# A change to a kernel

A Trainium2 kernel in raw Bass. Each change is traced through the code before it is run; then its result is given, and at the end why.

## The inputs

From the reference program:

~~~python
D_MODEL = 1024
BATCH = 1
SEQ = 128
DEPTH = 1
DEC_BATCH = 1
DEC_SEQ = 512
PAST_LEN = 128
F32 = jnp.float32
GRID_W = 64
D_MIX = 512
A_HEADS = 8
A_HD = 64
A_LORA_W = 64
A_LORA_A = 64
A_LORA_G = 128
B_HEADS = 8
B_HD = 64
WIN_R = 8
WIN_C = 16
C_GROUP = 16
C_GROUPS = D_MIX // C_GROUP
C_STATE = 64
N_EXPERTS = 64
TOP_K = 8
N_GROUPS = 8
TOPK_GROUPS = 4
D_EXPERT = 128
D_SHARED = 128
ROUTED_SCALE = 2.5
LN_EPS = 1e-5
GN_EPS = 64e-5
NEG = -1e30
Q_BLOCK = 128
DN_ALPHA = (2 * DEPTH) ** 0.25
DN_BETA = (8 * DEPTH) ** -0.25
A_COLS = 3 * D_MIX + 2 * A_LORA_W + 2 * A_LORA_A + A_LORA_G
IN_COLS = A_COLS + 3 * D_MIX + D_MIX + 3 * D_MODEL
kernel_name = 'hybrid_rwkv7_natten_s5_moe_diffusion_step'
~~~

The reference program's inputs, by name, type and shape:

~~~text
x_prompt: float32 [1, 128, 1024]
x_sample: float32 [1, 512, 1024]
c: float32 [1, 1024]
cache_na_k: float32 [1, 1, 8, 128, 64]
cache_na_v: float32 [1, 1, 8, 128, 64]
state_rwkv: float32 [1, 1, 2, 8, 64, 64]
state_s5_re: float32 [1, 1, 2, 32, 64]
state_s5_im: float32 [1, 1, 2, 32, 64]
c_ctx: float32 [1024]
w_ada: float32 [1, 1024, 6144]
b_ada: float32 [1, 6144]
w_in: float32 [1, 1024, 7040]
rwkv_mu: float32 [1, 1920]
rwkv_w0: float32 [1, 2, 512]
rwkv_w2: float32 [1, 2, 64, 512]
rwkv_a0: float32 [1, 2, 512]
rwkv_a2: float32 [1, 2, 64, 512]
rwkv_g2: float32 [1, 128, 512]
rwkv_kk: float32 [1, 512]
rwkv_ka: float32 [1, 512]
rwkv_rk: float32 [1, 512]
rwkv_gn_g: float32 [1, 512]
rwkv_gn_b: float32 [1, 512]
na_rpb: float32 [1, 8, 15, 31]
s5_a_re: float32 [1, 2, 32, 64]
s5_a_im: float32 [1, 2, 32, 64]
s5_log_dt: float32 [1, 2, 32]
s5_b_re: float32 [1, 32, 64, 16]
s5_b_im: float32 [1, 32, 64, 16]
s5_c_re: float32 [1, 32, 16, 64]
s5_c_im: float32 [1, 32, 16, 64]
s5_d: float32 [1, 512]
s5_w_glu: float32 [1, 512, 512]
s5_b_glu: float32 [1, 512]
w_branch: float32 [1, 3, 512, 1024]
w_out: float32 [1, 1024, 1024]
ln1_g: float32 [1, 1024]
ln1_b: float32 [1, 1024]
router_w: float32 [1, 1024, 64]
router_bias: float32 [1, 64]
exp_w_gate: float32 [1, 64, 1024, 128]
exp_w_up: float32 [1, 64, 1024, 128]
exp_w_down: float32 [1, 64, 128, 1024]
sh_w_gate: float32 [1, 1024, 128]
sh_w_up: float32 [1, 1024, 128]
sh_w_down: float32 [1, 128, 1024]
ln2_g: float32 [1, 1024]
ln2_b: float32 [1, 1024]
~~~

## The kernel

This version passes the check below. Parts that the changes do not touch are left out, as marked.

~~~python
import itertools
from contextlib import ExitStack
import concourse.bass as bass
from concourse import mybir
from concourse.alu_op_type import AluOpType as ALU
F32 = mybir.dt.float32
F32R = mybir.dt.float32r
I32 = mybir.dt.int32
U32 = mybir.dt.uint32
ACT = mybir.ActivationFunctionType
AX = mybir.AxisListType
ds = bass.ds
P = 128
D = 1024
KT = D // P
TS, TP = 512, 128
N = TS + TP
NT = N // P
MIX = 512
MT = MIX // P
HEADS, HD = 8, 64
ACOLS = 3 * MIX + 2 * 64 + 2 * 64 + 128
RT = ACOLS // P
QCOL, KCOL, VCOL, UCOL, GCOL = ACOLS, ACOLS + MIX, ACOLS + 2 * MIX, ACOLS + 3 * MIX, ACOLS + 4 * MIX
GRID_W, WIN_C, WIN_R = 64, 16, 8
GRID_H = TS // GRID_W
NDR, NDC = 2 * WIN_R - 1, 2 * WIN_C - 1
# ... lines 28 to 30 left out
E_N, E_F, TOPK = 64, 128, 8
EGROUPS, TOPG = 8, 4
# ... lines 33 to 41 left out
class Chain:
    def __init__(self, eng, sem, base=0):
        self.eng, self.sem, self.base, self.n = eng, sem, base, 0
    def __call__(self, ins):
        self.n += 1
        ins.then_inc(self.sem, 1)
        self.eng.wait_ge(self.sem, self.base + self.n)
class Mem:
    pass
def sems(nc, m, names):
    new = [nc.alloc_semaphore(name) for name in names.split()]
    m.phase_sems += new
    return new
def clear_sems(nc, m):
    nc.clear_and_free_semaphores(m.phase_sems)
    m.phase_sems = []
    nc.all_engine_barrier()
# ... lines 59 to 63 left out
G_N, G_CH, G_ST = 32, 16, 64
GP = G_N // 2
CH = 8
# ... lines 67 to 92 left out
def s5_cmul(eng, link, out_re, out_im, xr, xi, yr, yi, t, negate_im=False):
# ... lines 94 to 106 left out
def front_phase(nc, m, a):
    with ExitStack() as ctx:
        def sb(name, shape, dt=F32):
            return ctx.enter_context(nc.sbuf_tensor(name, shape, dt))
        def pb(name, shape):
            return ctx.enter_context(nc.psum_tensor(name, shape, F32))
# ... lines 113 to 123 left out
        ps_s, ps_p = pb("ps_s", [P, 2, 512]), pb("ps_p", [P, 2, 512])
# ... lines 125 to 128 left out
        def s5b(name, shape):
            return s5c.enter_context(nc.sbuf_tensor(name, shape, F32))
# ... lines 131 to 144 left out
        early = yc[:].rearrange("p k n -> p (k n)")
# ... lines 146 to 162 left out
        part = sb("ad_part", [P, 2, 2, 2 * P])
# ... lines 164 to 211 left out
        with nc.Block() as block:
# ... lines 213 to 311 left out
            def _(pool):
# ... lines 313 to 357 left out
                first, second = table(0), table(1)
# ... lines 359 to 377 left out
            def _(pe):
# ... lines 379 to 418 left out
                def local(i, d, j4):
# ... lines 420 to 422 left out
                    for j in range(4):
                        jj = 4 * j4 + j
                        for c in range(2):
                            for e in range(2):
                                pr = slice(e * G_ST, (e + 1) * G_ST)
# ... lines 428 to 440 left out
                def lora_mm(n):
                    kind, f, d = lora(n)
                    wt, tile = (w2, LW_T) if kind == 0 else (a2, LA_T)
                    pr = slice(d * HD, (d + 1) * HD)
# ... lines 445 to 662 left out
            def _(dve):
# ... lines 664 to 749 left out
                first, second = table(0), table(1)
# ... lines 751 to 875 left out
def s5_scan(nc, m, a):
    NSL = 2 * NC
    with ExitStack() as ctx:
        def sb(name, shape):
            return ctx.enter_context(nc.sbuf_tensor(name, shape, F32))
# ... lines 881 to 884 left out
        vt = sb("s5_vta", [P, 2, 2, GP, CH, G_CH])
# ... lines 886 to 890 left out
        def pb(name, shape):
            return ctx.enter_context(nc.psum_tensor(name, shape, F32))
# ... lines 893 to 896 left out
        ps_g = pb("ps_5g", [P, 2, 512])
# ... lines 898 to 902 left out
        gs = sb("s5_gs", [P, 2, N])
# ... lines 904 to 909 left out
            def _(sp):
                for c in range(2):
                    for d in range(2):
                        sp.dma_start(atT[:, c, d].rearrange("p j q -> p (j q)"), m.at_dram[c, d]).then_inc(at_land[2 * c + d], 16)
                for t in range(GATE_RING):
                    gate_weights(nc, m, a, sp, t)
                sp.dma_start(tt_sb[:].rearrange("p g q -> p (g q)"), m.tt_dram).then_inc(m.s_lt, 16)
                for c in range(2):
                    for d in range(2):
                        sp.dma_start(vt[:, c, d].rearrange("p j t h -> p (j t h)"), m.vt_dram[c, d]).then_inc(m.s_lt, 16)
                for t in range(GT_S5):
                    sp.wait_ge(m.g5_mm, t + 1)
                    gate_weights(nc, m, a, sp, t + GATE_RING)
                    sp.wait_ge(m.g5_sg, t + 1)
                    sp.dma_start(m.g_dram[t], gs[:, t % 2]).then_inc(g5_out[t % 2], 16)
                for b in range(2):
                    sp.wait_ge(g5_out[b], 16 * (GT_S5 // 2))
# ... lines 927 to 1020 left out
        with nc.Block() as block:
            @block.sync
            def _(sp):
                sp.dma_start(glu_w, a["s5_w_glu"].rearrange("(k p) n -> p k n", p=P)).then_inc(m.s_glu_w, 16)
                for f in range(MT):
                    sp.wait_ge(m.s_yc5, f + 1)
                    sp.dma_start(m.y_dram[2, :, f], yc[:, f]).then_inc(m.s_sp5, 16)
            @block.gpsimd
            def _(pool):
                pool.wait_ge(m.s_fin_sb, 1)
                pool.dma_start(a["new_s5_re"].rearrange("d (j e) p -> (d j) (e p)", e=2), finT[0:32, :]).then_inc(m.s_out5, 16)
                pool.dma_start(a["new_s5_im"].rearrange("d (j e) p -> (d j) (e p)", e=2), finT[32:64, :]).then_inc(m.s_out5, 16)
                pool.wait_ge(m.s_out5, 32)
            @block.tensor
            def _(pe):
                nc.tensor.transpose(ps_g[0:G_ST, 0, 0:P], fin[:].rearrange("p c d j -> p (c d j)"), m.ident[:]).then_inc(m.s_fin_mm, 1)
                pe.wait_ge(m.s_lt, 80)
                def outputs(j4):
# ... lines 1039 to 1045 left out
                    for j in range(4):
                        for d in range(2):
                            for c in range(2):
                                for e in range(2):
                                    pr = slice(e * G_ST, (e + 1) * G_ST)
# ... lines 1051 to 1055 left out
                def turned(f):
                    pe.wait_ge(m.s_y5_sb, f + 1)
                    pe.wait_ge(m.s_wt_sb, f + 1)
                    if f:
                        pe.wait_ge(m.s_f5_sb, 2 * f)
                    for t in range(CH):
                        last = nc.tensor.transpose(ps_u[:, t // 4, t % 4, 0:NC], ut[0:NC, f, t * P:(t + 1) * P],
                                                   m.ident[0:NC, 0:NC])
                    last.then_inc(m.s_f5_mm, 1)
# ... lines 1065 to 1084 left out
            def _(dve):
                V = nc.vector
                dve.wait_ge(m.s_fin_mm, 1)
                V.tensor_copy(finT, ps_g[0:G_ST, 0, 0:P]).then_inc(m.s_fin_sb, 1)
# ... lines 1089 to 1109 left out
            def _(act):
                def evict(j4):
                    act.wait_ge(m.s_y5_mm, 2 * j4 + 2)
                    nc.scalar.activation(by_token(j4, 1), y_out(j4, 1), ACT.Identity).then_inc(m.s_wt_sb, 1)
# ... lines 1114 to 1129 left out
GT = 3 * D // P
RF_PAD = 7552
GT_S5 = 8
GATE_RING = 3
def gate_weights(nc, m, a, eng, t):
    eng.dma_start(m.g_w[:, t % GATE_RING], a["w_in_t"][:, :, GCOL + t * P:GCOL + (t + 1) * P]).then_inc(m.g_land[t % GATE_RING], 16)
FILL_START = "GGGGAGGGGA"
FILL_GRAM, FILL_LAST, FILL_TURNED, FILL_MID, FILL_LEVEL = "GA", "G", "AG", "GA", "A"
FILL_RHS, FILL_SOLVE, FILL_STATE, FILL_NEXT = "G", "G", "GA", "GA"
def rwkv_phase(nc, m, a):
    with ExitStack() as ctx:
        def sb(name, shape):
            return ctx.enter_context(nc.sbuf_tensor(name, shape, F32))
        m.vt = m.yc[:].rearrange("p k n -> p (k n)").rearrange("p (t c) -> p t c", t=NT)
        m.yo = sb("yo", [P, NT, MIX])
        m.lg = sb("lg", [P, N])
# ... lines 1146 to 1152 stand in the diff
    def __call__(self, pattern):
        for x in pattern:
            next(self.turn[x], None)
    def rest(self):
        self("AG" * (2 * NT))
def gate_lane(nc, m, a, ctx):
    hT, w, land, WR = m.hT, m.g_w, m.g_land, GATE_RING
    gs = ctx.enter_context(nc.sbuf_tensor("gt_s", [P, 2, N], F32))
    ps_s = ctx.enter_context(nc.psum_tensor("ps_gs", [P, 512], F32))
    ps_p = ctx.enter_context(nc.psum_tensor("ps_gp", [P, 512], F32))
    m.b_mm, m.b_sg, m.b_o0, m.b_o1 = sems(nc, m, "b_mm b_sg b_o0 b_o1")
# ... lines 1164 to 1168 left out
    def store(eng, t):
        eng.wait_ge(m.b_sg, t - GT_S5 + 1)
        eng.dma_start(m.g_dram[t], gs[:, t % 2]).then_inc(out[t % 2], 16)
# ... lines 1172 to 1183 left out
    def pe_lane(pe):
        for t in range(GT_S5, GT):
            pe.wait_ge(land[t % WR], 16 * (t // WR + 1))
# ... lines 1187 to 1195 left out
    def act_lane(act):
        for t in range(GT_S5, GT):
# ... lines 1198 to 1203 left out
            nc.scalar.activation(gs[:, t % 2, TS:N], ps_p[:, 0:TP], ACT.Sigmoid).then_inc(m.b_sg, 1)
# ... lines 1205 to 1209 left out
        last = mm(out[b], l[:, b], r, start=start, stop=stop)
    return last
def attention_lane(nc, m, a, ctx):
# ... lines 1213 to 1215 left out
    def sb(name, shape):
        return ctx.enter_context(nc.sbuf_tensor(name, shape, F32))
# ... lines 1218 to 1229 left out
    rpb_dram = nc.dram_tensor("rpb_dram", [HEADS * NDR, 127], F32)
    (m.n_ck, m.n_cv, m.n_rpb, m.n_rp0, m.n_rp, m.n_rpw, m.n_rev, m.n_lo, m.n_msk, m.n_tlo, m.n_thi, m.n_in0, m.n_in1,
     m.n_ck_mm, m.n_ckT, m.n_sc, m.n_lk, m.n_st, m.n_ex, m.n_tr, m.n_pA, m.n_pD, m.n_pv, m.n_o, m.n_rc, m.n_yt, m.n_yz,
     m.n_w0, m.n_w1) = sems(
        nc, m, "n_ck n_cv n_rpb n_rp0 n_rp n_rpw n_rev n_lo n_msk n_tlo n_thi n_in0 n_in1 n_ck_mm n_ckT n_sc n_lk n_st n_ex "
        "n_tr n_pA n_pD n_pv n_o n_rc n_yt n_yz n_w0 n_w1")
    land, wrote = [m.n_in0, m.n_in1], [m.n_w0, m.n_w1]
# ... lines 1237 to 1240 left out
    def pair_in(eng, q):
# ... lines 1242 to 1244 left out
        eng.dma_start(zq[:, b], m.z_dram[q]).then_inc(land[b], 16)
        eng.dma_start(zk[:, b], m.z_dram[MT + q]).then_inc(land[b], 16)
        eng.dma_start(zv[:, b], m.zv_dram[:, :, q * P:(q + 1) * P].rearrange("t p c -> p t c")).then_inc(land[b], 16)
    def sp_lane(sp):
# ... lines 1249 to 1252 left out
        for h in heads():
            for o in range(HSLOTS):
# ... lines 1255 to 1257 left out
                if h + 1 < HEADS:
                    if o == 4:
# ... lines 1260 to 1262 left out
                        src = bass.AP(rpb_dram, (h + 1) * NDR * 127, [[1, GRID_W], [127, NDR], [1, GRID_W]])
# ... lines 1264 to 1358 left out
        V = nc.vector
# ... lines 1360 to 1401 left out
    def act_lane(act):
        A = nc.scalar.activation
# ... lines 1404 to 1410 left out
        for h in range(HEADS):
            for i in range(NT):
# ... lines 1413 to 1423 left out
                if i < QT:
# ... lines 1425 to 1427 left out
                    A(pT[:, 0:TS], ps_x[:], ACT.Identity).then_inc(m.n_pA, 1)
# ... lines 1429 to 1431 left out
def rwkv_units(nc, m, a):
    STEPS = TS // P
    UNITS = 2 * (STEPS + 1)
    LJ = LEVELS - 1
    with ExitStack() as ctx:
        def sb(name, shape):
            return ctx.enter_context(nc.sbuf_tensor(name, shape, F32))
# ... lines 1439 to 1458 left out
        (m.c_vt, m.c_sg, m.c_ab, m.c_in, m.c_one, m.c_cs, m.c_d, m.c_ex, m.c_stage, m.c_gr, m.c_L, m.c_gd, m.c_y1, m.c_xd, m.c_x1, m.c_lj, m.c_g,
         m.c_gsb, m.c_yg, m.c_xg, m.c_yup, m.c_xup, m.c_kb_mm, m.c_kb, m.c_bo_mm, m.c_bo, m.c_stz, m.c_sts, m.c_rh_mm,
         m.c_rh, m.c_u_mm, m.c_un, m.c_y_mm, m.c_y, m.c_s_mm, m.c_s, m.c_st, m.c_sum, m.c_mu, m.c_yc, m.c_sq, m.c_sqs,
         m.c_var, m.c_pow, m.c_nrm, m.c_gn) = sems(
# ... lines 1463 to 1478 left out
        with nc.Block() as block:
            @block.sync
            def _(sp):
# ... lines 1482 to 1492 left out
                sp.wait_ge(m.s_sp5, 16 * MT)
                sp.dma_start(m.vt[:], m.vtok_dram.rearrange("t p c -> p t c")).then_inc(m.c_vt, 16)
                sp.dma_start(m.lg[:], m.lg_dram).then_inc(m.c_vt, 16)
                for n in range(UNITS):
                    fill(FILL_GRAM + FILL_LAST + FILL_TURNED + 5 * FILL_MID + 4 * FILL_LEVEL)
                    if n + 2 < UNITS:
                        load(n + 2)
                    if n == 1:
                        sp.dma_start(m.g2w[:], a["rwkv_g2"]).then_inc(m.f_w, 16)
                        sp.dma_start(m.gng[:], a["rwkv_gn_g"].partition_broadcast(P)).then_inc(m.f_gn, 16)
# ... lines 1503 to 1508 stand in the diff
                fill = Lane(t_pe(pe), g_pe(pe))
                fill(FILL_START)
                for n in range(UNITS):
                    d = n % 2
                    pe.wait_ge(m.c_ab, n + 1)
                    r_, a_, k_, b_ = rh[:, d], ah[:, d], kh[:], bh[:]
                    rows, cols = coupling(d)
                    if n:
                        pe.wait_ge(m.c_un, n)
                        pe.wait_ge(m.c_s, n)
# ... lines 1519 to 1562 left out
                    for j in range(LJ):
# ... lines 1564 to 1595 left out
                        for g in range(2):
# ... lines 1597 to 1606 left out
                            for q in range(MT):
                                if j == LJ - 1:
                                    yg = mm(bank[g][cols, q, 0:HD], xi[rows, g, q, :], gg[rows, g, q, :], start=True, stop=True)
                                else:
                                    for own, other in ((half[0], half[1]), (half[1], half[0])):
                                        yg = mm(bank[g][own, q, 0:HD], xi[other, g, q, :], gg[other, g, q, :], start=True, stop=True)
                                    for b in half:
                                        xg = mm(bank[2 + g][b, q, 0:HD], gg[b, g, q, :], xi[b, g, q, :], start=True, stop=True)
# ... lines 1615 to 1757 left out
            def _(act):
# ... lines 1759 to 1780 left out
                for n in range(UNITS):
# ... lines 1782 to 1791 left out
                    for b, out in ((2, ktok), (3, btok)):
                        act.wait_ge(m.c_kb_mm, n * 2 + b - 1)
                        A(out[:], bank[b][:].rearrange("p q c -> p (q c)"), ACT.Identity).then_inc(m.c_kb, 1)
                    fill(FILL_TURNED[1])
                    for j in range(LJ):
                        for g in range(2):
# ... lines 1798 to 1800 left out
                            A(gg[b, g], bank[g][b, :, 0:HD], ACT.Identity).then_inc(m.c_gsb, 1)
                        if j == LJ - 1:
                            for e in range(2):
                                act.wait_ge(m.c_rh_mm, n * 2 + 2)
                                A(rhs[:, e], bank[2 + e][:, :, 0:HD], ACT.Identity).then_inc(m.c_rh, 1)
# ... lines 1806 to 1814 left out
                    A(un[:], u_ps, ACT.Identity, scale=-1.0).then_inc(m.c_un, 1)
# ... lines 1816 to 1818 left out
                    for e in range(2):
                        act.wait_ge(m.c_y_mm, n * 2 + e + 1)
                        A(ys[:, e:HEADS:2, :], bank[2 + e][:, :, 0:HD], ACT.Identity).then_inc(m.c_y, 1)
# ... lines 1822 to 1825 left out
            def _(pool):
                G = nc.gpsimd
                fill = Lane(t_pool(pool), iter(()))
                def hats(n):
# ... lines 1830 to 1834 left out
                    if n >= 2:
                        pool.wait_ge(m.c_s_mm, n - 1)
# ... lines 1837 to 1841 left out
                def centre(n):
                    pool.wait_ge(m.c_mu, n + 1)
                    G.tensor_tensor(ys[:], ys[:], mv[:, 1].unsqueeze(2).to_broadcast([P, HEADS, HD]), ALU.subtract).then_inc(m.c_yc, 1)
                def scaled(n):
# ... lines 1846 to 1848 left out
                    G.tensor_tensor(ys[:], ys[:], mv[:, 3].unsqueeze(2).to_broadcast([P, HEADS, HD]), ALU.mult).then_inc(m.c_nrm, 1)
# ... lines 1850 to 1852 left out
                    yo = m.yo[:, chunk(n), :]
                    G.tensor_tensor(yo, yo, ys[:].rearrange("p h v -> p (h v)"), ALU.add).then_inc(m.c_gn, 1)
                hats(0)
                fill(FILL_START)
                for n in range(UNITS):
# ... lines 1858 to 1874 left out
                        if j == 1 and n:
                            scaled(n - 1)
                        if j < LJ - 1:
                            fill(FILL_MID)
                        if j < LJ - 1:
                            fill(FILL_LEVEL)
                    if n + 1 < UNITS:
                        hats(n + 1)
                    fill(FILL_RHS + FILL_SOLVE + FILL_STATE + FILL_NEXT)
# ... lines 1884 to 1983 stand in the diff
            @block.sync
            def _(sp):
                for t, (n, f) in enumerate(ORDER):
# ... lines 1987 to 2014 stand in the diff
                    if t and t % FT == 0:
                        pe.wait_ge(m.g_ylo, MT + t // FT)
                    if t >= 2:
                        pe.wait_ge(m.g_pr, t - 1)
                    for o, sl in ((pb_0[:, b, 0:NH], slice(0, NH)), (pb_1[:, b, 0:NH], slice(NH, N))):
                        for k in range(MT):
                            if t == 0:
                                pe.wait_ge(m.g_ylo, k + 1)
# ... lines 2023 to 2028 stand in the diff
                def rounded(t):
                    act.wait_ge(land[t % 4], 16 * (t // 4 + 1))
                    if t >= 2:
# ... lines 2032 to 2067 stand in the diff
                        dve.wait_ge(m.g_sum, t - FT - 1)
                    o = mT[:, f] if t < FT else pr[:, b]
                    V.tensor_tensor(o[:, 0:NH], gs[:, t % 4, 0:NH], pb_0[:, b, 0:NH], ALU.mult)
                    V.tensor_tensor(o[:, NH:N], gs[:, t % 4, NH:N], pb_1[:, b, 0:NH], ALU.mult).then_inc(m.g_pr, 1)
                    if t >= FT:
                        dve.wait_ge(m.g_pr, t + 1)
                        V.tensor_tensor(mT[:, f], mT[:, f], pr[:, b], ALU.add).then_inc(m.g_sum, 1)
                    if t % FT == FT - 2 and t // FT < 2:
                        branch(t // FT + 1)
def norm_stats(V, dve, link, m, x, st, mv, sqv, sq, t):
    V.bn_stats(st[:, 0], x[:, 0:512])
    link(V.bn_stats(st[:, 1], x[:, 512:1024]))
    link(V.bn_aggr(mv[:, 0:2], st.rearrange("p s c -> p (s c)")))
# ... lines 2081 to 2084 left out
JOBS = (N * TOPK + E_N * (SLOTS - 1)) // SLOTS + 1
JG = 4
GROUPS = (JOBS + JG - 1) // JG
JCOLS = JG * GROUPS + JG
def residual_router_phase(nc, m, a):
    FT = D // P
    GE = E_N // EGROUPS
    mT = m.mT
    SELECT = ((0, 2), (2, 4), (4, 5))
    with ExitStack() as ctx:
        def sb(name, shape, dt=F32):
            return ctx.enter_context(nc.sbuf_tensor(name, shape, dt))
        wo, g1, s2, b2 = m.wo, m.g1, m.s2, m.b2
        lng, lnb = sb("mg_lng", [P, D]), sb("mg_lnb", [P, D])
        h2, tp = m.xg[:, 0:2], m.xg[:, 2:4]
        st, mv = sb("mg_st", [P, NT, 2, 6]), sb("mg_mv", [P, NT, 4])
# ... lines 2101 to 2103 left out
        top, gates, slot = m.top, m.gates, m.slot
# ... lines 2105 to 2108 left out
        before, ones = sb("ro_before", [P, P]), sb("ro_ones", [P, P])
# ... lines 2110 to 2119 left out
        ps_t = ctx.enter_context(nc.psum_tensor("ps_mtr", [P, 2, 512], F32))
# ... lines 2121 to 2125 left out
        (m.o_h2, m.o_hw0, m.o_hw1, m.o_mm, m.o_dve, m.o_sq, m.o_nrm, m.o_ln, m.o_t_mm, m.o_ht, m.o_tp, m.o_pl, m.o_sqv, m.o_lv,
         m.t_w, m.t_b, m.t_mm, m.t_sc, m.t_iota, m.t_const, m.t_dve, m.t_ch, m.t_cnt, m.t_hot, m.t_tid, m.t_je, m.t_row,
         m.u_w, m.u_wd, m.u_up, m.u_sg, m.u_hu, m.u_hh, m.u_dn, m.u_acc) = sems(
# ... lines 2129 to 2131 left out
        with nc.Block() as block:
            @block.sync
            def _(sp):
                sp.dma_start(lng[:], a["ln1_g"].partition_broadcast(P)).then_inc(m.o_lv, 16)
                sp.dma_start(lnb[:], a["ln1_b"].partition_broadcast(P)).then_inc(m.o_lv, 16)
                sp.dma_start(rw[:], a["router_w"].rearrange("(k p) e -> p k e", p=P)).then_inc(m.t_w, 16)
                sp.dma_start(rb[:], a["router_bias"].partition_broadcast(P)).then_inc(m.t_b, 16)
                sp.dma_start(wg[:], a["sh_w_gate"].rearrange("(k p) f -> p k f", p=P)).then_inc(m.u_w, 16)
                sp.dma_start(wu[:], a["sh_w_up"].rearrange("(k p) f -> p k f", p=P)).then_inc(m.u_w, 16)
                sp.dma_start(wd[:], a["sh_w_down"]).then_inc(m.u_wd, 16)
                for t in range(NT):
                    sp.wait_ge(m.o_h2, t + 1)
                    sp.dma_start(m.h2_dram[t * P:(t + 1) * P, :], h2[:, t % 2]).then_inc(m.o_hw[t % 2], 16)
                sp.wait_ge(m.o_hw[0], 16 * ((NT + 1) // 2))
                sp.wait_ge(m.o_hw[1], 16 * (NT // 2))
            @block.gpsimd
            def _(pool):
# ... lines 2149 to 2155 left out
                G.iota(tok_i[:, NT * TOPK:], pattern=[[0, 1]], base=0, channel_multiplier=1).then_inc(m.t_iota, 1)
# ... lines 2157 to 2269 left out
            def _(act):
# ... lines 2271 to 2274 left out
                def turned(t):
                    for h in range(2):
                        act.wait_ge(m.o_t_mm, 2 * t + h + 1)
                        A(m.h2T[:, 4 * h:4 * h + 4, t * P:(t + 1) * P], ps_t[:, h].rearrange("p (k c) -> p k c", k=4),
                          ACT.Identity).then_inc(m.o_ht, 1)
# ... lines 2280 to 2300 left out
            def _(dve):
# ... lines 2302 to 2322 left out
                def select(i):
# ... lines 2324 to 2335 left out
                    for t in range(t0, t1):
                        gj = grp[:, t].unsqueeze(1).to_broadcast([P, EGROUPS, EGROUPS])
# ... lines 2338 to 2411 left out
def moe_phase(nc, m, a):
    with ExitStack() as ctx:
        def sb(name, shape, dt=F32):
            return ctx.enter_context(nc.sbuf_tensor(name, shape, dt))
# ... lines 2416 to 2418 left out
        xg = m.xg
# ... lines 2420 to 2425 left out
        ps_g, ps_u = (ctx.enter_context(nc.psum_tensor(x, [P, 512], F32)) for x in ("ps_jg", "ps_ju"))
# ... lines 2427 to 2441 left out
        with nc.Block() as block:
            @block.sync
            def _(sp):
                def group(i):
                    for s in range(JG):
                        n = i * JG + s
                        e = sp.value_load(m.jobs[0:1, ds(n, 1)], min_val=0, max_val=E_N - 1)
                        wait(sp, m.j_up, n - (JG - 1))
                        sp.dma_start(wg[:, s], gate_w[ds(e, 1)].rearrange("e p k f -> p (e k) f")).then_inc(w_land[s], 16)
                        sp.dma_start(wu[:, s], up_w[ds(e, 1)].rearrange("e p k f -> p (e k) f")).then_inc(w_land[s], 16)
                        wait(sp, m.j_dn, n - (JG - 1))
                        sp.dma_start(wd[:, s], a["exp_w_down"][ds(e, 1)].rearrange("e f d -> f (e d)")).then_inc(d_land[s], 16)
                run(sp, group)
# ... lines 2455 to 2526 left out
            def _(act):
                def turned(s, n):
                    act.wait_ge(m.j_turn, n + 1)
                    wait(act, m.j_up, n - 1)
                    nc.scalar.activation(xT[:, s], ps_x[:, s].rearrange("p (k c) -> p k c", k=KT), ACT.Identity).then_inc(m.j_xt, 1)
# ... lines 2532 to 2577 left out
def combine_phase(nc, m, a):
    with ExitStack() as ctx:
        def sb(name, shape, dt=F32):
            return ctx.enter_context(nc.sbuf_tensor(name, shape, dt))
# ... lines 2582 to 2587 left out
        g2, lng, lnb = m.g2, m.ln2g, m.ln2b
        st = sb("cb_st", [P, NT, 2, 6])
# ... lines 2590 to 2599 left out
        with nc.Block() as block:
            @block.sync
            def _(sp):
                y_tok = m.yj_dram.rearrange("(t p j) d -> t p j d", p=P, j=TOPK)
                for q in range(2 * NT):
                    if q >= NR:
                        t, h = (q - NR) // 2, q % 2
                        sp.wait_ge(m.e_mm, 2 * t + h + 1)
                        if h:
                            sp.wait_ge(m.e_used, (t + 1) * (TOPK - BYPE))
                    j0 = (q % 2) * HALF
                    if q == 0:
                        sp.dma_start(rows[0][:, 0:HALF // 2], y_tok[0, :, 0:HALF // 2, :]).then_inc(m.e_first, 16)
                        sp.dma_start(rows[0][:, HALF // 2:], y_tok[0, :, HALF // 2:HALF, :]).then_inc(m.e_land[0], 16)
                    else:
                        sp.dma_start(rows[q % NR], y_tok[q // 2, :, j0:j0 + HALF, :]).then_inc(m.e_land[q % NR], 16)
                sp.wait_ge(m.e_aff, 2)
                sp.dma_start(a["y_prompt"][:, left], m.acc[:, NT - 1, left]).then_inc(m.e_outl, 16)
                sp.wait_ge(m.e_outl, 16)
            @block.gpsimd
            def _(pool):
                def weights(t):
                    nc.gpsimd.tensor_tensor(weight(t), m.ident[:].unsqueeze(1).to_broadcast([P, BYPE, P]),
                                            m.gj[:, t, 0:BYPE].unsqueeze(2).to_broadcast([P, BYPE, P]), ALU.mult).then_inc(m.e_dg, 1)
# ... lines 2624 to 2637 left out
            def _(pe):
                for t in range(NT):
                    pe.wait_ge(m.e_dg, t + 1)
                    if t >= 2:
                        pe.wait_ge(m.e_sum, t - 1)
                    for j in range(BYPE):
                        b = piece(t, j)
                        if b == 0 and j == 0:
                            pe.wait_ge(m.e_first, 16)
                        elif j % HALF == (HALF // 2 if b == 0 else 0):
                            pe.wait_ge(m.e_land[b % NR], 16 * (b // NR + 1))
                        for h in range(2):
                            last = nc.tensor.matmul(ps[:, t % 2, ts512(h)], weight(t)[:, j, :], rows[b % NR][:, j % HALF, ts512(h)],
                                                    start=(j == 0), stop=(j == BYPE - 1))
                        if j == HALF - 1 or j == BYPE - 1:
                            last.then_inc(m.e_mm, 1)
            @block.scalar
            def _(act):
                for t in range(NT):
                    act.wait_ge(m.e_sqv, t + 1)
                    nc.scalar.activation(mv[:, t, 3:4], mv[:, t, 2:3], ACT.Sqrt).then_inc(m.e_sq, 1)
            @block.vector
            def _(dve):
                V = nc.vector
                link = Chain(dve, m.e_dve)
                for t in range(NT):
                    x, c = m.acc[:, t], t // (NT - 1)
                    for j in range(BYPE, TOPK):
# ... lines 2666 to 2669 left out
                        V.scalar_tensor_tensor(x, rows[b % NR][:, j % HALF], m.gj[:, t, j:j + 1], x, ALU.mult, ALU.add).then_inc(m.e_used, 1)
                    dve.wait_ge(m.e_used, (t + 1) * (TOPK - BYPE))
# ... lines 2672 to 2677 left out
                    V.tensor_scalar(x, x, mv[:, t, 0:1], mv[:, t, 3:4], ALU.subtract, ALU.mult).then_inc(m.e_nrm, 1)
# ... lines 2679 to 2684 left out
def build(nc, a):
# ... lines 2686 to 2689 left out
    m.yj_dram = nc.dram_tensor("yj_dram", [N * TOPK, D], F32).ap()
    m.u_dram = nc.dram_tensor("u_dram", [8, P, MT, N], F32).ap()
    m.g_dram = nc.dram_tensor("g_dram", [GT, P, N], F32).ap()
# ... lines 2693 to 2695 left out
    m.tt_dram = nc.dram_tensor("tt_dram", [P, G_N * P], F32).ap()
    m.vtok_dram = nc.dram_tensor("vtok_dram", [NT, P, MIX], F32).ap()
    m.lg_dram = nc.dram_tensor("lg_dram", [P, N], F32).ap()
    m.zv_dram = nc.dram_tensor("zv_dram", [NT, P, MIX], F32).ap()
    m.y_dram = nc.dram_tensor("y_dram", [3, P, MT, N], F32).ap()
    with ExitStack() as ctx:
        m.phase_sems = []
        def sb(stack, name, shape):
            return stack.enter_context(nc.sbuf_tensor(name, shape, F32))
        m.ident = sb(ctx, "ident", [P, P])
# ... lines 2706 to 2711 stand in the diff
            m.lev = sb(mixer, "lev", [P, 2, LEVELS, P])
            m.smask, m.imask = sb(mixer, "smask", [P, 2, P]), sb(mixer, "imask", [P, 2, P])
            m.st, m.rkh = sb(mixer, "st", [P, 2, MT, HD]), sb(mixer, "rkh", [P, MT, 2])
            m.bon, m.neghalf = sb(mixer, "bon", [P, NT, HEADS]), sb(mixer, "neghalf", [P, HEADS])
            m.hT = sb(mixer, "hT", [P, KT, N])
            m.yc = sb(mixer, "yc", [P, MT, N])
            front_phase(nc, m, a)
            clear_sems(nc, m)
            m.g_w = sb(mixer, "gt_w", [P, GATE_RING, KT, P])
            m.g_land = [nc.alloc_semaphore(f"g_land{r}") for r in range(GATE_RING)]
# ... lines 2722 to 2744 stand in the diff
            clear_sems(nc, m)
            m.g2 = sb(tail, "cb_g2", [P, 2, D])
            m.ln2g, m.ln2b = sb(tail, "cb_lng", [P, D]), sb(tail, "cb_lnb", [P, D])
            moe_phase(nc, m, a)
            clear_sems(nc, m)
            combine_phase(nc, m, a)
_INS = {
    "x_prompt": (TP, D), "x_sample": (TS, D), "c": (1, D), "cache_na_k": (HEADS, 128, HD),
    "cache_na_v": (HEADS, 128, HD), "state_rwkv": (2, HEADS, HD, HD), "state_s5_re": (2, 32, 64),
    "state_s5_im": (2, 32, 64), "c_ctx": (D,), "w_ada": (D, 6 * D), "b_ada": (6 * D,), "w_in": (D, GCOL + 3 * D),
    "rwkv_mu": (ACOLS,), "rwkv_w0": (2, MIX), "rwkv_w2": (128, MIX), "rwkv_a0": (2, MIX), "rwkv_a2": (128, MIX),
    "rwkv_g2": (128, MIX), "rwkv_kk": (MIX,), "rwkv_ka": (MIX,), "rwkv_rk": (MIX,), "rwkv_gn_g": (MIX,),
    "rwkv_gn_b": (MIX,), "na_rpb": (HEADS * NDR, NDC), "s5_a_re": (2, 32, 64), "s5_a_im": (2, 32, 64),
    "s5_log_dt": (2, 32), "s5_b_re": (32, 64, 16), "s5_b_im": (32, 64, 16), "s5_c_re": (32, 16, 64),
    "s5_c_im": (32, 16, 64), "s5_d": (MIX,), "s5_w_glu": (MIX, MIX), "s5_b_glu": (MIX,), "w_branch": (3, MIX, D),
    "w_out": (D, D), "ln1_g": (D,), "ln1_b": (D,), "router_w": (D, E_N), "router_bias": (E_N,),
    "exp_w_gate": (E_N, D, E_F), "exp_w_up": (E_N, D, E_F), "exp_w_down": (E_N, E_F, D), "sh_w_gate": (D, E_F),
    "sh_w_up": (D, E_F), "sh_w_down": (E_F, D), "ln2_g": (D,), "ln2_b": (D,),
}
_OUTS = {"y_prompt": (TP, D), "y_sample": (TS, D), "new_k": (HEADS, TP, HD), "new_v": (HEADS, TP, HD),
         "new_rwkv": (2, HEADS, HD, HD), "new_s5_re": (2, 32, 64), "new_s5_im": (2, 32, 64)}
_RETURNED = {"y_prompt": (1, TP, D), "y_sample": (1, TS, D), "new_k": (1, 1, HEADS, TP, HD),
             "new_v": (1, 1, HEADS, TP, HD), "new_rwkv": (1, 1, 2, HEADS, HD, HD), "new_s5_re": (1, 1, 2, 32, 64),
# ... lines 2768 to 2774 left out
    for name, shape in _INS.items():
        arrays["in_" + name] = np.ascontiguousarray(inputs[name]).reshape(shape)
        a[name] = nc.dram_tensor("in_" + name, shape, F32, kind="ExternalInput").ap()
    for name, shape in _OUTS.items():
# ... lines 2779 to 2782 left out
~~~

## The check

Each version is built for the chip and then run in the instruction-level simulator with its race detector on. The run must end, and the outputs must be finite and agree with the reference within bounds. A version can fail by a data race, a semaphore race, a deadlock, NaN or inf, wrong values, a read of memory that it has not written, or a refusal by the build. The simulator fills memory that was never written with NaN and refuses most reads of bytes that still belong to an earlier tile.

## Change 1, to the kernel above

~~~diff
--- before.py
+++ after.py
@@ -1146,7 +1146,6 @@
         m.g2w, m.gng, m.gnb = (sb(x, [P, MIX]) for x in ("rf_g2", "rf_gng", "rf_gnb"))
         m.f_w, m.f_gn = sems(nc, m, "f_w f_gn")
         rwkv_units(nc, m, a)
-        rwkv_finish(nc, m, a)
 class Lane:
     def __init__(self, attn, gate):
         self.turn = {"A": attn, "G": gate}
@@ -1503,6 +1502,8 @@
                         sp.dma_start(m.gnb[:], a["rwkv_gn_b"].partition_broadcast(P)).then_inc(m.f_gn, 16)
                     fill(FILL_LEVEL + FILL_RHS + FILL_SOLVE + FILL_STATE + FILL_NEXT)
                 fill.rest()
+                sp.wait_ge(m.c_s_mm, UNITS)
+                m.merge_first(sp)
             @block.tensor
             def _(pe):
                 mm = nc.tensor.matmul
@@ -1884,100 +1885,67 @@
                 centre(UNITS - 1)
                 scaled(UNITS - 1)
                 fill.rest()
-def rwkv_finish(nc, m, a):
-    with ExitStack() as ctx:
-        def sb(name, shape):
-            return ctx.enter_context(nc.sbuf_tensor(name, shape, F32))
-        g2, gg_, gb = m.g2w, m.gng, m.gnb
-        bv = sb("rf_bv", [P, NT, HEADS, HD])
-        so = sb("rf_so", [HD, 2, HEADS, HD])
-        sb("rf_under", [P, RF_PAD])
-        ya = sb("rf_ya", [P, MT, N])
-        ps_g = ctx.enter_context(nc.psum_tensor("ps_fg", [P, 2, 512], F32))
-        ps_t = ctx.enter_context(nc.psum_tensor("ps_ft", [P, 2, 512], F32))
-        ps_s = ctx.enter_context(nc.psum_tensor("ps_fs", [P, 2, 512], F32))
-        (m.f_g_mm, m.f_bv, m.f_y, m.f_t_mm, m.f_t, m.f_s_mm, m.f_s, m.f_out, m.f_dve) = sems(
-            nc, m, "f_g_mm f_bv f_y f_t_mm f_t f_s_mm f_s f_out f_dve")
-        with nc.Block() as block:
-            @block.sync
-            def _(sp):
-                sp.wait_ge(m.f_s, 2)
-                sp.dma_start(a["new_rwkv"].rearrange("d h v k -> v d h k"), so[:]).then_inc(m.f_out, 16)
-                sp.wait_ge(m.f_t, NT)
-                sp.dma_start(m.y_dram[0], ya[:]).then_inc(m.f_ya, 16)
-                sp.wait_ge(m.f_out, 16)
-            @block.tensor
-            def _(pe):
-                for d in range(2):
-                    for q in range(MT):
-                        last = nc.tensor.transpose(ps_s[0:HD, d, q * P:(q + 1) * P], m.st[:, d, q, :], m.ident[:])
-                    last.then_inc(m.f_s_mm, 1)
-                pe.wait_ge(m.f_w, 16)
-                for t in range(NT):
-                    if t >= 2:
-                        pe.wait_ge(m.f_y, t - 1)
-                    nc.tensor.matmul(ps_g[:, t % 2, :], m.lg[:, t * P:(t + 1) * P], g2[:], start=True, stop=True).then_inc(m.f_g_mm, 1)
-                for t in range(NT):
-                    pe.wait_ge(m.f_y, t + 1)
-                    if t >= 2:
-                        pe.wait_ge(m.f_t, t - 1)
-                    for q in range(MT):
-                        last = nc.tensor.transpose(ps_t[:, t % 2, q * P:(q + 1) * P], m.yo[:, t, q * P:(q + 1) * P], m.ident[:])
-                    last.then_inc(m.f_t_mm, 1)
-            @block.gpsimd
-            def _(pool):
-                for t in range(NT):
-                    nc.gpsimd.tensor_tensor(bv[:, t], m.vt[:, t].rearrange("p (h v) -> p h v", h=HEADS),
-                                            m.bon[:, t].unsqueeze(2).to_broadcast([P, HEADS, HD]), ALU.mult).then_inc(m.f_bv, 1)
-            @block.vector
-            def _(dve):
-                V = nc.vector
-                link = Chain(dve, m.f_dve)
-                dve.wait_ge(m.f_gn, 32)
-                for t in range(NT):
-                    y = m.yo[:, t]
-                    link(V.tensor_tensor(y, y, gg_[:], ALU.mult))
-                    link(V.scalar_tensor_tensor(y, gb[:], 2.0, y, ALU.mult, ALU.add))
-                    dve.wait_ge(m.f_bv, t + 1)
-                    link(V.tensor_tensor(y, y, bv[:, t].rearrange("p h v -> p (h v)"), ALU.add))
-                    dve.wait_ge(m.f_g_mm, t + 1)
-                    V.tensor_tensor(y, y, ps_g[:, t % 2, :], ALU.mult).then_inc(m.f_y, 1)
-            @block.scalar
-            def _(act):
-                for d in range(2):
-                    act.wait_ge(m.f_s_mm, d + 1)
-                    nc.scalar.activation(so[:, d].rearrange("v h k -> v (h k)"), ps_s[0:HD, d, :], ACT.Identity).then_inc(m.f_s, 1)
-                for t in range(NT):
-                    act.wait_ge(m.f_t_mm, t + 1)
-                    nc.scalar.activation(ya[:, :, t * P:(t + 1) * P], ps_t[:, t % 2, :].rearrange("p (q c) -> p q c", q=MT),
-                                         ACT.Identity).then_inc(m.f_t, 1)
 def mm3(nc, out, w_hi, w_lo, x_hi, x_lo, first, last):
     nc.tensor.matmul(out, w_hi, x_hi, start=first, stop=False)
     nc.tensor.matmul(out, w_hi, x_lo, start=False, stop=False)
     return nc.tensor.matmul(out, w_lo, x_hi, start=False, stop=last)
+MERGE_ORDER = [(n, f) for n in (1, 2, 0) for f in range(D // P)]
+def merge_buffers(nc, m, a, tail, out, prefix=""):
+    def sb(stack, name, shape, dt=F32):
+        return stack.enter_context(nc.sbuf_tensor(prefix + name, shape, dt))
+    m.gj = sb(tail, "gj", [P, NT, TOPK])
+    m.slot, m.gates = sb(tail, "ro_slot", [P, NT, E_N]), sb(tail, "ro_gates", [P, NT, E_N])
+    m.top = sb(tail, "ro_top", [P, NT, 8])
+    m.row, m.tid = (sb(tail, x, [P, JCOLS], I32) for x in ("row", "tid"))
+    m.jobs, m.last_group = (sb(tail, x, [1, w], I32) for x, w in (("jobs", P), ("last_group", 1)))
+    m.x1 = sb(tail, "x1", [P, NT, D])
+    m.mT = sb(tail, "mT", [P, D // P, N])
+    m.acc = sb(tail, "acc", [P, NT, D])
+    m.xg = sb(tail, "me_xg", [P, JG, D])
+    m.h2T = sb(tail, "h2T", [P, KT, N])
+    m.wo = sb(out, "mg_wo", [P, D // P, D])
+    m.mods = sb(out, "mg_mods", [P, 3, 2, D])
+    m.g1, m.s2, m.b2 = (m.mods[:, i] for i in range(3))
+    def part(x, spec, start, size):
+        return x[:].rearrange(spec)[:, start:start + size]
+    y_in = part(m.mods, "p a c d -> p (a c d)", 0, 2 * MT * N).rearrange("p (b k n) -> p b k n", b=2, k=MT)
+    m.y_in = [y_in[:, 0], y_in[:, 1]]
+    m.m_w = part(m.h2T, "p k n -> p (k n)", 0, 4 * MIX).rearrange("p (r k c) -> p r k c", r=4, k=MT)
+    m.m_gs = part(m.h2T, "p k n -> p (k n)", 4 * MIX, 4 * N).rearrange("p (r n) -> p r n", r=4)
+    m.m_pr = part(m.xg, "p s d -> p (s d)", 0, 2 * N).rearrange("p (b n) -> p b n", b=2)
+    m.f_so = part(m.xg, "p s d -> p (s d)", F_SO, 2 * MIX).rearrange("p (d h k) -> p d h k", d=2, h=HEADS)
+    m.f_bv = part(m.acc, "p t d -> p (t d)", 0, NT * MIX).rearrange("p (t h v) -> p t h v", t=NT, h=HEADS)
+    m.f_ya = part(m.x1, "p t d -> p (t d)", F_YA, MT * N).rearrange("p (k n) -> p k n", k=MT)
+F_SO, F_YA = 2184, 2056
+def merge_first(nc, m, a, sp, w, gs, y_in):
+    w_br = a["w_branch"].rearrange("n (k p) d -> n p k d", p=P)
+    for t, (n, f) in enumerate(MERGE_ORDER[:4]):
+        sp.dma_start(w[:, t], w_br[n, :, :, f * P:(f + 1) * P]).then_inc(m.g_land_w[t], 16)
+        if t == 0:
+            for k in range(MT):
+                sp.dma_start(y_in[:, k], m.y_dram[n, :, k]).then_inc(m.g_quarter[k], 16)
+        sp.dma_start(gs[:, t], m.g_dram[n * (D // P) + f]).then_inc(m.g_land_s[t], 16)
 def merge_phase(nc, m, a):
     FT = D // P
     NH = N // 2
-    ORDER = [(n, f) for n in (1, 2, 0) for f in range(FT)]
+    ORDER = MERGE_ORDER
     LAST = len(ORDER)
-    mT = m.mT
+    mT, w, gs, pr, y_in = m.mT, m.m_w, m.m_gs, m.m_pr, m.y_in
+    bv, so, ya = m.f_bv, m.f_so, m.f_ya
+    g2, gg_, gb = m.g2w, m.gng, m.gnb
     with ExitStack() as c2:
         def sb2(name, shape, dt=F32):
             return c2.enter_context(nc.sbuf_tensor(name, shape, dt))
         y_hi, y_lo = sb2("mg_yh", [P, 2, MT, N], F32R), sb2("mg_yl", [P, 2, MT, N], F32R)
         w_hi, w_lo = sb2("mg_wh", [P, 2, MT, P], F32R), sb2("mg_wl", [P, 2, MT, P], F32R)
-        pr = m.xg[:].rearrange("p s d -> p (s d)")[:, 0:2 * N].rearrange("p (b n) -> p b n", b=2)
-        y_in = m.acc[:].rearrange("p t d -> p (t d)")[:, 0:2 * MT * N].rearrange("p (b k n) -> p b k n", b=2, k=MT)
-        h2_flat = m.h2T[:].rearrange("p k n -> p (k n)")
-        w = h2_flat[:, 0:4 * MIX].rearrange("p (r k c) -> p r k c", r=4, k=MT)
-        gs = h2_flat[:, 4 * MIX:4 * MIX + 4 * N].rearrange("p (r n) -> p r n", r=4)
         pb_0, pb_1 = (c2.enter_context(nc.psum_tensor(x, [P, 2, 512], F32)) for x in ("ps_b0", "ps_b1"))
-        (m.g_q0, m.g_q1, m.g_q2, m.g_q3, m.g_y1, m.g_y2, m.g_w0, m.g_w1, m.g_w2, m.g_w3, m.g_s0, m.g_s1, m.g_s2, m.g_s3, m.g_yhi, m.g_ylo, m.g_whi,
-         m.g_wlo, m.g_b_mm, m.g_pr, m.g_sum, m.o_w, m.o_x, m.o_g) = sems(
-            nc, m, "g_q0 g_q1 g_q2 g_q3 g_y1 g_y2 g_w0 g_w1 g_w2 g_w3 g_s0 g_s1 g_s2 g_s3 g_yhi g_ylo g_whi g_wlo g_b_mm g_pr g_sum "
-            "o_w o_x o_g")
-        y_quarter, y_land = [m.g_q0, m.g_q1, m.g_q2, m.g_q3], {1: m.g_y1, 2: m.g_y2}
-        land, g_land = [m.g_w0, m.g_w1, m.g_w2, m.g_w3], [m.g_s0, m.g_s1, m.g_s2, m.g_s3]
+        ps_g = c2.enter_context(nc.psum_tensor("ps_fg", [P, 2, 512], F32))
+        ps_t = c2.enter_context(nc.psum_tensor("ps_ft", [P, 2, 512], F32))
+        (m.g_y2, m.g_yhi, m.g_ylo, m.g_whi, m.g_wlo, m.g_b_mm, m.g_pr, m.g_sum, m.o_w, m.o_x, m.o_g) = sems(
+            nc, m, "g_y2 g_yhi g_ylo g_whi g_wlo g_b_mm g_pr g_sum o_w o_x o_g")
+        (m.f_g_mm, m.f_bvd, m.f_y, m.f_t_mm, m.f_t, m.f_s_mm, m.f_s, m.f_out, m.f_dve) = sems(
+            nc, m, "f_g_mm f_bvd f_y f_t_mm f_t f_s_mm f_s f_out f_dve")
+        y_quarter, land, g_land = m.g_quarter, m.g_land_w, m.g_land_s
         w_br = a["w_branch"].rearrange("n (k p) d -> n p k d", p=P)
         w_out = a["w_out"].rearrange("(k p) d -> p k d", p=P)
         with nc.Block() as block:
@@ -1987,28 +1955,50 @@
                     if t >= 4:
                         sp.wait_ge(m.g_wlo, t - 3)
                         sp.wait_ge(m.g_pr, t - 3)
-                    if t == 4:
-                        sp.dma_start(y_in[:, 1], m.y_dram[ORDER[FT][0]]).then_inc(m.g_y1, 16)
-                    if t == 12:
-                        sp.wait_ge(m.f_ya, 16)
-                        sp.dma_start(y_in[:, 0], m.y_dram[ORDER[2 * FT][0]]).then_inc(m.g_y2, 16)
-                    sp.dma_start(w[:, t % 4], w_br[n, :, :, f * P:(f + 1) * P]).then_inc(land[t % 4], 16)
-                    if t == 0:
-                        for k in range(MT):
-                            sp.dma_start(y_in[:, 0, k], m.y_dram[n, :, k]).then_inc(y_quarter[k], 16)
-                    sp.dma_start(gs[:, t % 4], m.g_dram[n * FT + f]).then_inc(g_land[t % 4], 16)
+                    if t == 3:
+                        sp.dma_start(y_in[1], m.y_dram[ORDER[FT][0]]).then_inc(m.g_y2, 16)
+                        sp.wait_ge(m.f_s, 2)
+                        sp.dma_start(a["new_rwkv"].rearrange("d h v k -> v d h k"), so[0:HD]).then_inc(m.f_out, 16)
+                    if t >= 4:
+                        sp.dma_start(w[:, t % 4], w_br[n, :, :, f * P:(f + 1) * P]).then_inc(land[t % 4], 16)
+                        sp.dma_start(gs[:, t % 4], m.g_dram[n * FT + f]).then_inc(g_land[t % 4], 16)
                     if t % 3 == 2:
                         sp.dma_start(m.wo[:, t // 3], w_out[:, t // 3]).then_inc(m.o_w, 16)
+                sp.wait_ge(m.f_out, 16)
             @block.gpsimd
             def _(pool):
                 G = nc.gpsimd
+                BONUS = {0: (0, 1), 1: (2, 3), 2: (4,)}
                 for t in range(LAST):
                     pool.wait_ge(m.g_whi, t + 1)
                     if t >= 2:
                         pool.wait_ge(m.g_b_mm, t - 1)
                     G.tensor_tensor(w_lo[:, t % 2], w[:, t % 4], w_hi[:, t % 2].bitcast(F32), ALU.subtract).then_inc(m.g_wlo, 1)
+                    for i in BONUS.get(t, ()):
+                        G.tensor_tensor(bv[:, i], m.vt[:, i].rearrange("p (h v) -> p h v", h=HEADS),
+                                        m.bon[:, i].unsqueeze(2).to_broadcast([P, HEADS, HD]), ALU.mult).then_inc(m.f_bvd, 1)
             @block.tensor
             def _(pe):
+                def gated(i):
+                    if i >= 2:
+                        pe.wait_ge(m.f_y, i - 1)
+                    nc.tensor.matmul(ps_g[:, i % 2, :], m.lg[:, i * P:(i + 1) * P], g2[:], start=True, stop=True).then_inc(m.f_g_mm, 1)
+                def turned(i):
+                    pe.wait_ge(m.f_y, i + 1)
+                    if i >= 2:
+                        pe.wait_ge(m.f_t, i - 1)
+                    else:
+                        pe.wait_ge(m.f_s, i + 1)
+                    for q in range(MT):
+                        last = nc.tensor.transpose(ps_t[:, i % 2, q * P:(q + 1) * P], m.yo[:, i, q * P:(q + 1) * P], m.ident[:])
+                    last.then_inc(m.f_t_mm, 1)
+                for d in range(2):
+                    for q in range(MT):
+                        last = nc.tensor.transpose(ps_t[0:HD, d, q * P:(q + 1) * P], m.st[:, d, q, :], m.ident[:])
+                    last.then_inc(m.f_s_mm, 1)
+                pe.wait_ge(m.f_w, 16)
+                gated(0)
+                gated(1)
                 for t in range(LAST):
                     b, y = t % 2, t // FT % 2
                     pe.wait_ge(m.g_wlo, t + 1)
@@ -2023,6 +2013,10 @@
                             last = mm3(nc, o, w_hi[:, b, k, :], w_lo[:, b, k, :], y_hi[:, y, k, sl], y_lo[:, y, k, sl],
                                        k == 0, k == MT - 1)
                     last.then_inc(m.g_b_mm, 1)
+                    if 1 <= t <= NT:
+                        turned(t - 1)
+                        if t + 1 < NT:
+                            gated(t + 1)
             @block.scalar
             def _(act):
                 A = nc.scalar.activation
@@ -2032,36 +2026,69 @@
                         act.wait_ge(m.g_b_mm, t - 1)
                     A(w_hi[:, t % 2], w[:, t % 4], ACT.Identity).then_inc(m.g_whi, 1)
                 def branch(b):
-                    act.wait_ge(y_land[b], 16)
-                    if b == 2:
+                    if b == 1:
+                        act.wait_ge(m.g_y2, 16)
+                        src = y_in[1]
+                    else:
+                        act.wait_ge(m.f_t, NT)
                         act.wait_ge(m.g_b_mm, FT)
-                    A(y_hi[:, b % 2], y_in[:, b % 2], ACT.Identity).then_inc(m.g_yhi, 1)
+                        src = ya
+                    A(y_hi[:, b % 2], src, ACT.Identity).then_inc(m.g_yhi, 1)
                 rounded(0)
                 for k in range(MT):
                     act.wait_ge(y_quarter[k], 16)
-                    A(y_hi[:, 0, k], y_in[:, 0, k], ACT.Identity).then_inc(m.g_yhi, 1)
+                    A(y_hi[:, 0, k], y_in[0][:, k], ACT.Identity).then_inc(m.g_yhi, 1)
+                for d in range(2):
+                    act.wait_ge(m.f_s_mm, d + 1)
+                    A(so[0:HD, d].rearrange("v h k -> v (h k)"), ps_t[0:HD, d, :], ACT.Identity).then_inc(m.f_s, 1)
                 ROWS = [(row, which, c) for row, which in ((m.g1, GATE1), (m.s2, SCALE2), (m.b2, SHIFT2)) for c in range(2)]
                 for t in range(LAST):
                     if t + 1 < LAST:
                         rounded(t + 1)
-                    if 1 <= t <= len(ROWS):
-                        row, which, c = ROWS[t - 1]
+                    if 1 <= t <= NT:
+                        act.wait_ge(m.f_t_mm, t)
+                        A(ya[:, :, (t - 1) * P:t * P], ps_t[:, (t - 1) % 2, :].rearrange("p (q c) -> p q c", q=MT),
+                          ACT.Identity).then_inc(m.f_t, 1)
+                    if FT <= t < FT + len(ROWS):
+                        row, which, c = ROWS[t - FT]
+                        if t == FT:
+                            act.wait_ge(m.g_ylo, MT + 1)
                         act.dma_start(row[:, c], m.mods_dram[c, which * D:(which + 1) * D].partition_broadcast(P)).then_inc(m.o_g, 16)
                     if t % FT == FT - 3 and t // FT < 2:
                         branch(t // FT + 1)
+                act.wait_ge(m.g_ylo, MT + 2)
+                act.wait_ge(m.f_bvd, NT)
                 act.dma_start(m.x1[:, 0:NT - 1], a["x_sample"].rearrange("(t p) d -> p t d", p=P)).then_inc(m.o_x, 16)
                 act.dma_start(m.x1[:, NT - 1], a["x_prompt"]).then_inc(m.o_x, 16)
             @block.vector
             def _(dve):
                 V = nc.vector
+                link = Chain(dve, m.f_dve)
                 def branch(b):
                     dve.wait_ge(m.g_yhi, MT + b)
-                    V.tensor_tensor(y_lo[:, b % 2], y_in[:, b % 2], y_hi[:, b % 2].bitcast(F32), ALU.subtract).then_inc(m.g_ylo, 1)
+                    V.tensor_tensor(y_lo[:, b % 2], y_in[1] if b == 1 else ya, y_hi[:, b % 2].bitcast(F32),
+                                    ALU.subtract).then_inc(m.g_ylo, 1)
+                def finish(i):
+                    y = m.yo[:, i]
+                    if i == 0:
+                        dve.wait_ge(m.f_gn, 32)
+                    link(V.tensor_tensor(y, y, gg_[:], ALU.mult))
+                    link(V.scalar_tensor_tensor(y, gb[:], 2.0, y, ALU.mult, ALU.add))
+                    dve.wait_ge(m.f_bvd, i + 1)
+                    link(V.tensor_tensor(y, y, bv[:, i].rearrange("p h v -> p (h v)"), ALU.add))
+                    dve.wait_ge(m.f_g_mm, i + 1)
+                    V.tensor_tensor(y, y, ps_g[:, i % 2, :], ALU.mult).then_inc(m.f_y, 1)
                 for k in range(MT):
                     dve.wait_ge(m.g_yhi, k + 1)
-                    V.tensor_tensor(y_lo[:, 0, k], y_in[:, 0, k], y_hi[:, 0, k].bitcast(F32), ALU.subtract).then_inc(m.g_ylo, 1)
+                    V.tensor_tensor(y_lo[:, 0, k], y_in[0][:, k], y_hi[:, 0, k].bitcast(F32), ALU.subtract).then_inc(m.g_ylo, 1)
                 for t, (n, f) in enumerate(ORDER):
                     b = t % 2
+                    if t < NT:
+                        finish(t)
+                    if t == 3:
+                        dve.wait_ge(m.f_bvd, NT)
+                    if t == FT:
+                        dve.wait_ge(m.f_t_mm, NT)
                     dve.wait_ge(m.g_b_mm, t + 1)
                     dve.wait_ge(g_land[t % 4], 16 * (t // 4 + 1))
                     if t >= 2 and t >= FT + 2:
@@ -2706,6 +2733,9 @@
         m.pcol = sb(ctx, "pcol", [P, NPCOL])
         m.modT = sb(ctx, "modT", [P, 2, KT, 2])
         m.c_silu = sb(ctx, "c_silu", [P, KT, 2])
+        with ExitStack() as early:
+            merge_buffers(nc, m, a, early, early, "e_")
+            first = m.m_w, m.m_gs, m.y_in[0]
         with ExitStack() as mixer:
             m.pc = sb(mixer, "s5_pc", [P, 4, 2, GP])
             m.a8 = sb(mixer, "s5_a8", [P, 2, 2, 2, GP])
@@ -2722,23 +2752,14 @@
             m.s_sp5 = nc.alloc_semaphore("s_sp5")
             s5_scan(nc, m, a)
             clear_sems(nc, m)
-            m.f_ya = nc.alloc_semaphore("f_ya")
+            lands = [nc.alloc_semaphore(f"g_{x}{r}") for x in "qws" for r in range(4)]
+            m.phase_sems += lands
+            m.g_quarter, m.g_land_w, m.g_land_s = lands[0:4], lands[4:8], lands[8:12]
+            m.merge_first = lambda sp: merge_first(nc, m, a, sp, *first)
             rwkv_phase(nc, m, a)
         with ExitStack() as tail:
-            m.x1 = sb(tail, "x1", [P, NT, D])
-            m.mT = sb(tail, "mT", [P, D // P, N])
-            m.h2T = sb(tail, "h2T", [P, KT, N])
-            m.acc = sb(tail, "acc", [P, NT, D])
-            m.gj = sb(tail, "gj", [P, NT, TOPK])
-            m.slot, m.gates = sb(tail, "ro_slot", [P, NT, E_N]), sb(tail, "ro_gates", [P, NT, E_N])
-            m.top = sb(tail, "ro_top", [P, NT, 8])
-            m.row, m.tid = (tail.enter_context(nc.sbuf_tensor(x, [P, JCOLS], I32)) for x in ("row", "tid"))
-            m.jobs, m.last_group = (tail.enter_context(nc.sbuf_tensor(x, [1, w], I32)) for x, w in (("jobs", P), ("last_group", 1)))
-            m.xg = sb(tail, "me_xg", [P, JG, D])
             with ExitStack() as out:
-                m.wo = sb(out, "mg_wo", [P, D // P, D])
-                m.g1, m.s2, m.b2 = (sb(out, x, [P, 2, D]) for x in ("mg_g1", "mg_s2", "mg_b2"))
-                clear_sems(nc, m)
+                merge_buffers(nc, m, a, tail, out)
                 merge_phase(nc, m, a)
                 nc.all_engine_barrier()
                 residual_router_phase(nc, m, a)
~~~

### Trace

1. The diff in order.
- `rwkv_phase`: the call of `rwkv_finish` goes.
- `rwkv_units`, sync engine: after `fill.rest()` it waits `m.c_s_mm` for `UNITS` and issues `merge_first`.
- `rwkv_finish` goes, with its block, PSUM, the `f_ya` store into `y_dram[0]` and its semaphores. `merge_buffers`, `merge_first`, `F_SO`, `F_YA` arrive.
- `merge_phase`: aliases `bv`, `so`, `ya`, `pr`, `y_in`; PSUM `ps_fg`, `ps_ft`; nine `f_` semaphores; finish work is spread over all engines.
- `build`: an early allocation with prefix `e_` is made and released, 12 landing semaphores are added, and the `clear_sems` before the merge goes.

2. Space. The tail holds the same tensors as before in another order, plus the same `y_hi`, `y_lo`, `w_hi`, `w_lo`, so there is no growth. PSUM: `pb_0`, `pb_1`, `ps_g`, `ps_t` are two banks each, eight in all, which is the Trainium skill's count per partition. Printed semaphores kept through the router: 2 + 12 + 4 + 29 + 46 + 20 + 35 = 148, under the 256 on the core, of which some are reserved. Fits.

3. Do the aliases hit live mixer data? Offsets are in floats after `c_silu`. Mixer: `pc` 0, `a8` 128, `lev` 256 (the five `FILL_MID` calls agree with `LEVELS` 7, so 1792), masks 2048, `st` 2560, `rkh` 3072, `bon` 3080, `neghalf` 3120, `hT` 3128, `yc`/`vt` 8248, `g_w` 10808, `yo` 13880, `lg` 16440, `g2w` 17080, `gng` 17592, `gnb` 18104, end 18616. Taking `SLOTS` as 128, which is not printed, the tail's small tensors come to 40 + 320 + 320 + 40 + 216 + 128 + 8 = 1072. Then `x1` is at 1072, `mT` 6192, `acc` 11312, `xg` 16432, `h2T` 20528, `wo` 25648, `mods` 33840. `F_YA` gives 1072 + 2056 = 3128, exactly `hT`; `F_SO` gives 16432 + 2184 = 18616, exactly past `gnb`. The constants confirm the sum.

4. Each alias. `ya` 3128–5688 lies in dead `hT`. `bv` 11312–13872 lies in dead `g_w`, ending 8 floats before `yo`. `so` 18616–19640 is clear of the finish inputs. `pr` 16432–17712 overlaps the last 8 floats of `yo`, all of `lg`, `g2w` and part of `gng`. It is first written at t = 8, after `dve.wait_ge(m.f_t_mm, NT)`: PE has then read all of `yo`, and the earlier `gated` matmuls are complete since matmuls complete in order. The vector engine's own reads of `gng` are linked. Closed.

5. `mT[:, f]` is written at t = f. f = 0..2 covers 6192–8112, dead `hT`. f = 3 covers 8112–8752 and touches `vt` at 8248; `if t == 3: dve.wait_ge(m.f_bvd, NT)` stands before it. f = 7 ends at 11312, where `bv` starts. Closed.

6. `x1` loads cover `st`, `bon` and `ya`. ACT has waited `f_s_mm` 2 (PE reads of `st`), then waits `g_ylo` 6 (`ya` read by DVE, itself after ACT's read through `g_yhi` 6) and `f_bvd` 5 (`bon`). All are completion signals, so the DMA cannot pass a reader. Closed.

7. Mods rows are loaded at t = 8..13 and overwrite `y_in`. ACT waits `g_ylo` 5 first: DVE has subtracted both branches, and its fifth subtraction waited `g_yhi` 5, the ACT rounding of `y_in[1]`. `g_y2` was met before that. Rows cover all of `mods` only from then. Closed.

8. Deadlock by hand. PE: state transposes, `gated(0)`, `gated(1)`, t = 0. DVE `finish(0)` needs `f_bvd` 1, from Pool after `g_wlo` 1. PE t = 1 then runs `turned(0)` (`f_y` 1, `f_s` 1) and `gated(2)` (`f_y` 1). DVE t = 2 needs `f_g_mm` 3, just issued, and `f_bvd` 3, given by Pool at t = 1. PE t = 3: `g_pr` 2, `turned(2)` needs `f_y` 3 and `f_t` 1; ACT gives `f_t` 1 at its t = 1 after `f_t_mm` 1. DVE t = 3 needs `f_g_mm` 4 from PE t = 2. PE t = 5 ends with `turned(4)`: `f_y` 5, `f_t` 3. ACT t = 5 waits `f_t_mm` 5, then `branch(1)`. The t = 4 loads of SP need `g_wlo` 1 and `g_pr` 1; its `f_s` 2 comes before ACT's loop. ACT t = 8 needs DVE's t = 6 branch, which needs `g_b_mm` 7 and hence `rounded(6)`, done. `branch(2)` at t = 13 needs `f_t` 5 and `g_b_mm` 8. PE t = 16 needs `g_ylo` 6, given at DVE t = 14. No cycle.

9. PSUM reuse. `ps_t` bank 0 holds state 0; `turned(0)` waits `f_s` 1, `turned(1)` waits `f_s` 2, later ones `f_t` i − 1. `gated(i)` waits `f_y` i − 1, so DVE has left that bank. The Trainium skill raises an error for two engines in one bank and quadrant; these waits keep them apart.

10. Values. Branch order is 1, 2, 0: `y_in[0]` from `y_dram[1]`, `y_in[1]` from `y_dram[2]`, the last from `ya`. `finish` keeps the four old operations, links and scale 2.0. `bv` is 5·512, `so` 2·8·64, `ya` 4·640: shapes match. Landing counts: `merge_first` gives the first 16 to each ring slot, t = 4 the second, as `16 * (t // 4 + 1)` expects; nothing clears them between. `m.f_bvd` replaces the semaphore name now taken by the buffer.

11. Does the early DMA overwrite something live? It writes 20528–25136 and 33840–36400, inside unit tensors, while other engines may still run `centre(9)` and `scaled(9)`. `c_s_mm` is one per unit (`pool.wait_ge(m.c_s_mm, n - 1)` in `hats`), so 10 means the last state matmul. `fill.rest()` runs SP's lanes to their end first. Where `ys`, `mv` and the lane buffers sit is left out, and so is the lanes' final wait on the `y_dram[1]` stores. The printed lines show no collision.

12. Does the next block start after the old one ends? The old finish block read `yo` and `st` with no wait of its own directly after the units block, and `clear_sems` clears before its barrier, so block ends join the engines. Early and tail bases are equal, as only `ctx` tensors lie below both; data landed under the `e_` names is read at the same addresses.

13. Weighing. Every printed overlap has its wait, the counts meet and no cycle exists. The riskiest access is `merge_first` writing into the live units region, held by `sp.wait_ge(m.c_s_mm, UNITS)` after `fill.rest()`; a data race there is the main residual risk. The forecast is a pass.

Verdict before the run: it passes the check (chance of passing: 75 in 100).

### Result

The version read memory that it had not written, or went out of bounds.

~~~text
RuntimeError: Attempt to read data for sbuf tensor h2T (id: 155) accessed memory that's potentially conflicting with
  - e_h2T (line 1895, 
~~~

## Trying a fix

The message, cut after "line 1895,", refuses a read made through `h2T` (id 155), because the bytes conflict with `e_h2T`. Change 1 lets `merge_first` write weights and gates through `first`, taken from the `e_` tensors. The later `merge_buffers(nc, m, a, tail, out)` replaces `m.m_w`, `m.m_gs` and `m.y_in` with views of new tensors at the same addresses. `rounded(0)` then reads `w[:, 0]` through `h2T`, although only `e_h2T` wrote it. Step 12 took equal addresses as enough. The first gate reads and the `y_in[0]` quarters, written through `e_mods`, have the same slip. A repair must let reader and writer share the tensor. Restoring all three views once in `build` covers every reader and the later ring loads.

~~~diff
--- before.py
+++ after.py
@@ -2761,4 +2761,5 @@
             with ExitStack() as out:
                 merge_buffers(nc, m, a, tail, out)
+                m.m_w, m.m_gs, m.y_in[0] = first
                 merge_phase(nc, m, a)
                 nc.all_engine_barrier()
~~~

All reads of the first landings and every ring reload now go through the tensors that `merge_first` wrote, while `y_in[1]` stays in `mods`. Addresses, space and semaphore counts do not change. The router later writes all of `h2T` before using it, and the modulation rows rewrite `mods`. The remaining risks are a conflict over the released early tensors and a race in the units region or on the left-out store waits, which the first fault may have hidden. A pass is likelier than not. Chance of passing: 79 in 100.

The patched version passed the check.

The pass confirms that `first` restores a matching writer and reader. It adds no wait and changes no address, so it only quiets the ownership check; it was not run on a chip. Nothing of the change is given up. The slip could also be mended by allocating the views once and reserving the space in the tail. The tensor that the try calls `e_mods` is named `prefix + "mg_mods"`, and that `rounded(0)` made the refused read is likely, not shown. Its forecast that the router writes all of `h2T` first rests on left-out lines.

## Why change 1 failed

The deciding rule is in the check's text: most reads of bytes that still belong to an earlier tile are refused. Ownership goes with the tensor that wrote the bytes, not with the address alone. Before the change, `merge_phase` loaded `w`, `gs` and `y_in` through the same views that it read.

Only the checker objects, as far as the code shows: both calls allocate in the same order after `c_silu`, so the addresses match, and `land`, `y_quarter` and `g_land` order the reads. On a chip: not run.

The trace in hindsight. Step 12 went wrong. It reached the very access and closed it with "data landed under the `e_` names is read at the same addresses". `nc.sbuf_tensor(prefix + name, shape, dt)` run twice makes two tensors. Following `*first` and `m.m_w` to their tensors would have shown slot 0 written under one name and read under another, with no write between them.

Step 13 ranked `merge_first` as riskiest, but only for a race with the units phase; no run shows that race.

The mixer offsets of step 3 recount correctly. Its tail sum is uneven: it rounds `last_group` up to 8 floats but leaves `row` and `tid` at 108 each, where the same rounding gives 112. With `SLOTS` still assumed to be 128, the sum is then 1080 and the tail offsets in steps 3 to 5 and 11 move up by 8. "The constants confirm the sum" does not hold on that count: `ya` starts 8 floats inside `hT`, and `so` starts 8 past `gnb`. `bv` then ends exactly at `yo` and `pr` begins at `lg`, so the overlap of `pr` with `yo` in step 4 goes; every overlap that remains keeps the wait that the trace gives it.

The terms of step 2 do add up to 148, but they leave out the three `g_land` semaphores and `s_sp5`, which no printed line frees; 152 is still under the 256 on the core, of which some are reserved.

To carry over. When a load is moved ahead of the allocation of its buffer through an earlier tensor at the same address, check that every read of those bytes, until they are written again, uses the tensor handle through which they were written, since this simulator tracks bytes by tensor as well as by address.
